# A change to a kernel

A Trainium2 kernel in raw Bass. Each change is traced through the code before it is run; then its result is given, and at the end why.

## The inputs

From the reference program:

~~~python
D_MODEL = 2048
BATCH = 1
SEQ = 256
DEPTH = 2
N_MIXERS = 2
N_META = 16
BLOCK = 128
WINDOW = 128
A_HEAD_DIM = 64
A_Q_HEADS = D_MODEL // A_HEAD_DIM
A_KV_HEADS = A_Q_HEADS // 8
A_GROUP = A_Q_HEADS // A_KV_HEADS
A_WIDTH = A_Q_HEADS * A_HEAD_DIM
A_KV_WIDTH = A_KV_HEADS * A_HEAD_DIM
A_IN = 2 * A_WIDTH + 2 * A_KV_WIDTH
B_HEAD_DIM = 128
B_HEADS = D_MODEL // B_HEAD_DIM
B_WIDTH = B_HEADS * B_HEAD_DIM
B_IN = 4 * B_WIDTH
B_PAD = BLOCK - N_META
N_BUCKETS = 32
MAX_DISTANCE = 128
N_A_LAYERS = (DEPTH + 1) // 2
N_B_LAYERS = DEPTH // 2
DEEPNORM_ALPHA = (2.0 * DEPTH) ** 0.25
DEEPNORM_BETA = (8.0 * DEPTH) ** -0.25
LN_EPS = 1e-5
NEG = -1e30
kernel_name = "hybrid_swa_sink_stickbreak_deepnorm"
_drawn_inputs = setup_inputs
def setup_inputs(seed: int = 0) -> dict:
    key = jax.random.key(seed)
    ks = jax.random.split(key, 10)
    f32 = jnp.float32
    nrm = jax.random.normal
    x = nrm(ks[0], (BATCH, SEQ, D_MODEL), f32)
    meta_tokens = nrm(ks[1], (N_META, D_MODEL), f32)
    rel_bias = 0.5 * nrm(ks[2], (N_BUCKETS, A_Q_HEADS), f32)
    w_in_a = nrm(ks[3], (N_A_LAYERS, D_MODEL, A_IN), f32) * D_MODEL ** -0.5
    sinks_a = 0.5 * nrm(ks[4], (N_A_LAYERS, A_Q_HEADS), f32)
    w_out_a = nrm(ks[5], (N_A_LAYERS, A_WIDTH, D_MODEL), f32) * (A_WIDTH ** -0.5 * DEEPNORM_BETA)
    w_in_b = nrm(ks[6], (N_B_LAYERS, D_MODEL, B_IN), f32) * D_MODEL ** -0.5
    w_out_b = nrm(ks[7], (N_B_LAYERS, B_WIDTH, D_MODEL), f32) * (B_WIDTH ** -0.5 * DEEPNORM_BETA)
    ln_g = 1.0 + 0.02 * nrm(ks[8], (DEPTH, D_MODEL), f32)
    ln_b = 0.02 * nrm(ks[9], (DEPTH, D_MODEL), f32)
    return {"x": x, "meta_tokens": meta_tokens, "rel_bias": rel_bias,
            "w_in_a": w_in_a, "sinks_a": sinks_a, "w_out_a": w_out_a,
            "w_in_b": w_in_b, "w_out_b": w_out_b, "ln_g": ln_g, "ln_b": ln_b}
def setup_inputs(seed=0):
    import zlib
    import numpy as np
    out = dict(_drawn_inputs(seed))
    spreads = {}
    factors = {'rel_bias': 3.276, 'sinks_a': 35.307}
    for name, (base, spread) in spreads.items():
        noise = np.random.default_rng([zlib.crc32(name.encode()), seed]).standard_normal(out[name].shape)
        drawn = base * np.exp(spread * noise) if base else spread * noise
        out[name] = __import__('jax').numpy.asarray(drawn.astype(out[name].dtype))
    for name, factor in factors.items():
        out[name] = (out[name] * factor).astype(out[name].dtype)
    return out
~~~

## The kernel

This version passes the check below. Parts that the changes do not touch are left out, as marked.

~~~python
import numpy as np
import concourse.bass as bass
from concourse import mybir
from contextlib import ExitStack
D = 2048
META = 16
SEQ = 256
T = META + SEQ
BLK = 128
KT = D // 128
HALF = KT // 2
CW = 256
ALPHA = (2.0 * 2) ** 0.25
EPS = 1e-5
NEG = -1e30
A_HD = 64
A_SCALE = A_HD ** -0.5
B_SCALE = 128 ** -0.5
N_BUCKETS = 32
LOC = 384
TAB = LOC + T
SW = 272 + 144 + 16
PT_M, PT_K1, PT_T, PT_K2 = 256, 272, 400, 416
B_K1, B_K2, B_Z = 256, 400, 416
B_Q1, B_Q2 = BLK - META, SEQ - META
SPINS, SPINS_2 = 14, 8
LN_SINGLE = 3
P_K, P_V, P_Q0 = 0, 1, 2
A_ITERS = 8
P_OUT_A = P_Q0 + 2 * A_ITERS
P_B = P_OUT_A + D // CW
B_ITERS = 8
P_OUT_B = P_B + 4 * B_ITERS
N_PAIRS = P_OUT_B + D // CW
N_CHUNKS = 2 * N_PAIRS
RAW_SLOTS = 2
SPLIT_SLOTS = 4
SPINS_0 = 19
WORK = 2 * 2 * D
def trunk(nc, xT, chunks, rel_bias, sinks, onehot, tab_mask, consts, ln_cols, ln_rows, table, out):
    f32, f32r = mybir.dt.float32, mybir.dt.float32r
    ALU, ACT, AX = mybir.AluOpType, mybir.ActivationFunctionType, mybir.AxisListType
    with ExitStack() as ctx:
        def sb(name, shape, dt=f32):
            return ctx.enter_context(nc.sbuf_tensor(name, shape, dt))
        def sem(name):
            return ctx.enter_context(nc.semaphore(name))
# ... lines 48 to 51 left out
        x_hi = sb("x_hi", [128, KT, T], f32r)
        x_lo = sb("x_lo", [128, KT, T], f32r)
        og_hi = sb("og_hi", [128, KT, T], f32r)
        og_lo = sb("og_lo", [128, KT, T], f32r)
        ident = sb("ident", [128, 128])
# ... lines 57 to 59 left out
        neg_ones_r = sb("neg_ones_r", [128, 128], f32r)
        mean_w = sb("mean_w", [128, 128])
        ln_gb = sb("ln_gb", [128, 2, KT])
# ... lines 63 to 67 left out
        small = sb("small", [128, 7, 12])
# ... lines 69 to 71 left out
        work = sb("work", [128, WORK])
        def carve(sizes):
            at, views = 0, {}
            for name, shape in sizes:
                n = int(np.prod(shape))
                v = work[:, at:at + n]
                if len(shape) == 2:
                    v = v.rearrange("p (a b) -> p a b", b=shape[1])
                if len(shape) == 3:
                    v = v.rearrange("p (a b c) -> p a b c", b=shape[1], c=shape[2])
                views[name] = v
                at += n
            assert at <= WORK, (at, WORK)
            return views
# ... lines 86 to 88 left out
        neg_sink = a["neg_sink"]
        setup = carve([("skip", (2 * HALF * CW,)), ("onehot", (TAB,)), ("mask", (TAB,)), ("rel", (N_BUCKETS,)),
                       ("consts", (6, 128)), ("tab", (TAB,)), ("sink", (A_ITERS * 12,))])
        ln = carve([("skip", (3400,)), ("shift", (T,)), ("pair", (T,)), ("c_sum", (T,)), ("sq_sum", (T,)), ("sq", (2, T))])
        ln_m2, ln_var, ln_rstd = (small.rearrange("p a b -> p (a b)")[:, n:n + 3] for n in (8, 12, 16))
        ahead = [x.rearrange("p a b -> p (a b)")[:, HALF * T:HALF * (T + CW)].rearrange("p (k c) -> p k c", c=CW)
                 for x in (x_hi, x_lo)]
        b = carve([("q", (2, SEQ)), ("kT", (2, T)), ("vT", (2, T)), ("V", (2, 384)),
                   ("w", (2, B_Z)), ("sp", (2, B_Z)), ("gate", (2, SEQ)), ("og", (SEQ,))])
        f = carve([("r", (2, D)), ("gb", (2, D))])
        bank = [ctx.enter_context(nc.psum_tensor(f"bank{n}", [128, 512], f32)) for n in range(8)]
# ... lines 100 to 103 left out
        last_acc = (bank[2:4], bank[4:6])
        k_acc_0 = bank[5:7]
        v_acc = bank[2:4]
        B_SLOTS = {(P_B, 1): 0, (P_B + 1, 0): 1, (P_B + 1, 1): 2, (P_B + 2, 0): 3}
        token_mean, token_sq = bank[3][:, 0:3], bank[3][:, 3:6]
        mean_rows, rstd_rows = bank[2][:, 0:T], bank[4][:, 0:T]
        def split_views(P, half):
            at = 2 * half_slot(P) + half
            if isinstance(P, int) and (P, half) == (P_B, 0):
                return ahead
            if isinstance(P, int) and (P, half) in B_SLOTS:
                at = B_SLOTS[P, half]
            return w_hi[:, at, :, :], w_lo[:, at, :, :]
        def scores_at(i, c):
            return bank[6:8] if isinstance(i, int) and i == 0 and c >= 2 else scores
# ... lines 119 to 121 left out
        hi_ready, lo_ready, half_used = sem("hi_ready"), sem("lo_ready"), sem("half_used")
        tile_full = [sem("tile_full0"), sem("tile_full1")]
        tile_free = [sem("tile_free0"), sem("tile_free1")]
# ... lines 125 to 129 left out
        x_hi_ready, x_lo_ready = sem("x_hi_ready"), sem("x_lo_ready")
# ... lines 131 to 140 left out
        pair_sum, mean_ready, shift_ready = sem("pair_sum"), sem("mean_ready"), sem("shift_ready")
        c_ready, c_summed, sq_ready, sq_summed = sem("c_ready"), sem("c_summed"), sem("sq_ready"), sem("sq_summed")
        ln_step, normed, h_offset = sem("ln_step"), sem("normed"), sem("h_offset")
        prepared_rows, rstd_ready, rows_centred = sem("prepared_rows"), sem("rstd_ready"), sem("rows_centred")
        first_step = sem("first_step")
        z_ready, sp_abs, sp_exp, sp_ln = sem("z_ready"), sem("sp_abs"), sem("sp_exp"), sem("sp_ln")
        sp_ready, sp_hi_ready, sp_lo_ready = sem("sp_ready"), sem("sp_hi_ready"), sem("sp_lo_ready")
        tail_ready, vtb_ready, vb_copied = sem("tail_ready"), sem("vtb_ready"), sem("vb_copied")
# ... lines 149 to 152 left out
        PT_A, PV_A, O_A = 2 * 2 * A_ITERS, 4 * A_ITERS, 2 * A_ITERS
        block = ctx.enter_context(nc.Block())
        X_PARTS = ((0, 1), (1, 2), (2, 4), (4, 8), (8, 12), (12, 16))
        X_A, X_EARLY = len(X_PARTS), 3
        KV_PARTS = ((0, 1), (1, 2), (2, 4), (4, 6), (6, 8))
# ... lines 158 to 161 left out
        KV_ORDER = [[0], [1], [2], [3, 4], [5], [6, 7, 8]]
# ... lines 163 to 168 left out
        def kv_step(n):
            return KV_PARTS[n][0] if n < len(KV_PARTS) else HALF + n - len(KV_PARTS)
        @block.sync
        def _(sp):
            def load(n, slot):
                sp.dma_start(raw[:, slot, :, :].rearrange("p t c -> p (t c)"), chunks[n]) \
                  .then_inc(raw_loaded[slot], 16)
            for n, cut in enumerate(X_PARTS):
                if n >= X_EARLY:
                    sp.dma_start(h[:, slice(*cut), :], xT[:, slice(*cut), :]).then_inc(x_loaded[n], 16)
                for m in KV_ORDER[n]:
                    if m < len(KV_PARTS):
# ... lines 181 to 202 left out
        def _(pe):
            mm = nc.tensor.matmul
            def project(P, m_hi, m_lo, cols, x_from=None, between=None, token_major=False, late=None,
                        banks=None, free_at=None):
                for half in range(2):
                    pe.wait_ge(lo_ready, 2 * P + half - 3)
                    hi_part, lo_part = split_views(P, half)
                    order = [(u, k) for u in range(2) for k in range(HALF)]
                    for u, k in order:
                        kt = half * HALF + k
                        if late and (half, u, k) == (1, 0, 4):
                            late()
                        if kt == 0 and not banks:
                            pe.wait_ge(tile_free[u], P if free_at is None else free_at)
                        if x_from and u == 0 and kt in x_from[1]:
                            pe.wait_ge(x_from[0], x_from[1].index(kt) + 1)
                        whi, wlo = hi_part[:, k, :], lo_part[:, k, :]
                        part = slice(u * 128, u * 128 + 128)
                        if token_major:
                            o = acc[u][:, 0:CW]
                            terms = ((m_hi[:, kt, part], whi), (m_lo[:, kt, part], whi),
                                     (m_hi[:, kt, part], wlo))
                        else:
                            o = (banks or acc)[u][:, 0:cols.stop - cols.start]
                            terms = ((whi[:, part], m_hi[:, kt, cols]), (whi[:, part], m_lo[:, kt, cols]),
                                     (wlo[:, part], m_hi[:, kt, cols]))
                        for n, (l, r) in enumerate(terms):
                            last = mm(o, l, r, start=(kt == 0 and n == 0), stop=(kt == KT - 1 and n == 2))
                        if half == 0 and (u, k) == order[-1]:
                            last.then_inc(half_used, 1)
                        if kt == KT - 1:
                            last.then_inc(tile_full[u], 1)
                    if half == 0 and between:
                        between()
            ALL, SEQ_COLS = slice(0, T), slice(META, T)
# ... lines 238 to 248 left out
            def x_arrived(kt):
                if kt in [lo for lo, _ in X_PARTS]:
                    pe.wait_ge(x_lo_ready, [lo for lo, _ in X_PARTS].index(kt) + 1)
# ... lines 252 to 363 left out
            def shift_mean():
                pe.wait_ge(pair_sum, 1)
                mm(bank[2][:, 0:T], mean_w[:], ln["pair"], start=True, stop=True).then_inc(mean_ready, 1)
            project(P_OUT_A + 1, og_hi, og_lo, ALL, between=shift_mean)
            with pe.Fori(1, 3) as j:
                for p in range(2):
                    project(P_OUT_A + 2 * j + p, og_hi, og_lo, ALL)
            project(P_B - 2, og_hi, og_lo, ALL)
            GROUPS = (slice(0, 128), slice(128, 256), slice(T - 128, T))
            def on_tokens(dst, rows, first=False, last=False):
                for n, group in enumerate(GROUPS):
                    m = mm(dst[:, n:n + 1], rows[:, group], mean_w[:, 0:1], start=first and n == 0, stop=last and n == 2)
                return m
            def means():
                pe.wait_ge(c_summed, KT - 2)
                pe.wait_ge(sq_summed, KT - 2)
                mm(mean_rows, mean_w[:], ln["c_sum"], start=True, stop=False)
                on_tokens(token_mean, ln["c_sum"], first=True)
                on_tokens(token_sq, ln["sq_sum"])
            project(P_B - 1, og_hi, og_lo, ALL, late=means)
            pe.wait_ge(tile_free[0], P_B)
            mm(mean_rows, mean_w[:], h[:, KT - 2, :], start=False, stop=False)
            on_tokens(token_mean, h[:, KT - 2, :])
            pe.wait_ge(sq_ready, KT - 1)
            on_tokens(token_sq, ln["sq"][:, 0, :])
            pe.wait_ge(tile_free[1], P_B)
            on_tokens(token_mean, h[:, KT - 1, :])
            pe.wait_ge(sq_ready, KT)
            on_tokens(token_sq, ln["sq"][:, 1, :], last=True).then_inc(mean_ready, 1)
            mm(mean_rows, mean_w[:], h[:, KT - 1, :], start=False, stop=True).then_inc(mean_ready, 1)
            def spin(count):
                for _ in range(count):
                    mm(spin_bank[:, 0:256], ident_r[:], mask_r[:, 0:256], start=True, stop=True)
            pe.wait_ge(consts_ready, 4)
            pe.wait_ge(o_read, O_A)
            spin(SPINS)
            pe.wait_ge(ln_step, 8)
            for n, (cols, at) in enumerate(((slice(0, 128), 0), (slice(128, 144), 0), (slice(144, T), 0))):
                m = mm(rstd_rows[:, cols], ln_rstd[:, n:n + 1].to_broadcast([128, 128]),
                       ident[:, at:at + cols.stop - cols.start], start=True, stop=True)
            m.then_inc(rstd_ready, 1)
            spin(SPINS_2)
            def scores_b(i):
                for u in range(2):
                    pe.wait_ge(tile_free[u], P_B + 4 * i + 2)
                    z, q, k = z_bank[u], b["q"][:, u, :], b["kT"][:, u, :]
                    if u == 0:
                        pe.wait_ge(pt_copied, PT_A + 2 * i)
                    mm(z[:, 0:B_K1], k[:, 0:128], q, start=True, stop=False)
                    mm(z[:, B_K1:B_K2], k[:, 128:256], q[:, B_Q1:SEQ], start=False, stop=False)
                    mm(z[:, B_K2:B_Z], k[:, T - 128:T], q[:, B_Q2:SEQ], start=False, stop=False)
                    mm(z[:, 0:B_Q1], ident_r[:], mask_r[:, 0:B_Q1], start=False, stop=False)
                    mm(z[:, B_K1:B_Z], ident_r[:], mask_r[:, 128:128 + B_Z - B_K1], start=False, stop=True) \
                        .then_inc(z_ready, 1)
# ... lines 418 to 429 left out
            def turn_values(i):
                for u in range(2):
                    pe.wait_ge(tile_free[u], P_B + 4 * i + 3)
                    if u == 0:
                        pe.wait_ge(o_read, O_A + 2 * i)
                    v, o = b["vT"][:, u, :], o_b[u]
                    nc.tensor.transpose(o[:, 0:128], v[:, 0:128], ident[:])
                    nc.tensor.transpose(o[:, 128:256], v[:, 128:256], ident[:])
                    nc.tensor.transpose(o[:, 256:384], v[:, T - 128:T], ident[:]).then_inc(vtb_ready, 1)
            def attend_b(i):
                pe.wait_ge(pt_copied, PT_A + 2 * (i + 1))
# ... lines 441 to 447 left out
            def queries_and_keys_0():
                for half in range(2):
                    for k in range(HALF):
# ... lines 451 to 461 left out
                        if kt == 0:
                            for u in range(2):
                                pe.wait_ge(tile_free[u], P_B)
                            pe.wait_ge(pt_copied, PT_A)
                            pe.wait_ge(x_hi_ready, X_A + 1)
                            for o, whi, wlo, xh, _ in tiles:
                                mm(o, whi, xh, start=True, stop=False)
                                mm(o, wlo, xh, start=False, stop=False)
                        if kt < 2 * LN_SINGLE:
                            pe.wait_ge(x_lo_ready, X_A + kt + 1)
                        elif kt % 2 == 0:
                            pe.wait_ge(x_lo_ready, X_A + LN_SINGLE + kt // 2 + 1)
                        for n, (o, whi, wlo, xh, xl) in enumerate(tiles):
                            if kt:
                                mm(o, whi, xh, start=False, stop=False)
# ... lines 477 to 479 left out
                            if kt == KT - 1:
                                last.then_inc(tile_full[n % 2], 1)
                            if kt == HALF - 1 and n % 2:
                                last.then_inc(half_used, 1)
                            elif kt < HALF - 1 and n == 1:
                                last.then_inc(first_step, 1)
            def body_b(i):
                P = P_B + 4 * i
                if isinstance(i, int):
                    queries_and_keys_0()
                else:
                    project(P, x_hi, x_lo, SEQ_COLS)
                    project(P + 1, x_hi, x_lo, ALL)
                project(P + 2, x_hi, x_lo, ALL, between=lambda: scores_b(i),
                        banks=v_acc_0 if isinstance(i, int) else None)
                def mid():
                    tails(i)
                    turn_values(i)
                project(P + 3, x_hi, x_lo, SEQ_COLS, between=mid)
                attend_b(i)
# ... lines 500 to 502 left out
            def residual_rows():
                pe.wait_ge(h_offset, KT)
                pe.wait_ge(o_read, O_A + KT)
                pe.wait_ge(pt_copied, PT_A + 2 * B_ITERS)
# ... lines 507 to 530 left out
                            last = mm(last_acc[u][P % 2][:, 0:CW], m[:, kt, part], w[:, slot, k, :],
                                      start=(kt == 0 and n == 0), stop=(kt == KT - 1 and n == 2))
                    last.then_inc(last_full, 1)
        def wait_slot_free(eng, P, half):
            if isinstance(P, int) and (P, half) == (P_B, 0):
                return
            if isinstance(P, int) and (P, half) in B_FREE:
                eng.wait_ge(*B_FREE[P, half])
            else:
                eng.wait_ge(half_used if half == 0 else tile_full[1], P - 1)
        B_FREE = {(P_B, 1): (half_used, P_B - 1), (P_B + 1, 0): (tile_full[1], P_B - 1),
                  (P_B + 1, 1): (half_used, P_B), (P_B + 2, 0): (tile_full[1], P_B),
                  (P_B + 3, 0): (tile_full[1], P_B + 2), (P_B + 3, 1): (half_used, P_B + 3)}
        def step_done(eng, n):
            if 2 * n >= HALF:
                eng.wait_ge(*((first_step, 2 * n - HALF + 3) if 2 * n < 2 * HALF - 2 else (half_used, P_B + 1)))
        @block.scalar
        def _(act):
            A = nc.scalar.activation
            for n, cut in enumerate(X_PARTS[:X_EARLY]):
                act.dma_start(h[:, slice(*cut), :], xT[:, slice(*cut), :]).then_inc(x_loaded[n], 16)
            nc.scalar.preload_act_table_set("exp_and_others")
            def split_hi(P, half):
                act.wait_ge(raw_loaded[half], 16 * (P - 1))
                wait_slot_free(act, P, half)
                A(split_views(P, half)[0], raw[:, half, :, :], ACT.Copy).then_inc(hi_ready, 1)
            def evac(P, u, dst, cols, scale=1.0):
                act.wait_ge(tile_full[u], P + 1)
                src = v_acc if isinstance(P, int) and P == P_V else acc
                A(dst, src[u][:, cols], ACT.Copy, scale=scale).then_inc(tile_free[u], 1)
            def x_part(n):
                act.wait_ge(x_loaded[n], 16)
                cut = slice(*X_PARTS[n])
                A(x_hi[:, cut, :], h[:, cut, :], ACT.Copy).then_inc(x_hi_ready, 1)
            def guess_rstd(y, v, ready, at, done):
                act.wait_ge(ready, at)
                A(y, v, ACT.Ln).then_inc(rs_guess, 1)
                act.wait_ge(rs_guess, done + 1)
                A(y, y, ACT.Exp, scale=-0.5).then_inc(rs_guess, 1)
            def kv_part_hi(n):
                act.wait_ge(kv_loaded[n], 16)
# ... lines 572 to 664 left out
            nc.scalar.preload_act_table_set("natural_log_exp_and_others")
            def square(t, u, ready, count):
                act.wait_ge(ready, count)
                if not (isinstance(t, int) and t + u < 2):
                    act.wait_ge(sq_summed, t + u - 1)
                A(ln["sq"][:, u, :], h[:, t + u, :], ACT.Square).then_inc(sq_ready, 1)
            split_hi(P_OUT_A + 2, 0)
            split_hi(P_OUT_A + 2, 1)
            act.wait_ge(mean_ready, 1)
            A(ln["shift"], bank[2][:, 0:T], ACT.Copy, scale=float(D // CW)).then_inc(shift_ready, 1)
            for u in range(2):
                square(0, u, c_ready, u + 1)
            with act.Fori(0, 2) as j:
                for p in range(2):
                    P = P_OUT_A + 1 + 2 * j + p
                    split_hi(P + 2, 0)
                    for u in range(2):
                        square(2 + 4 * j + 2 * p, u, tile_free[u], P + 1)
                    split_hi(P + 2, 1)
            split_hi(P_B - 1, 0)
            for u in range(2):
                square(KT - 6, u, tile_free[u], P_B - 2)
            split_hi(P_B - 1, 1)
            split_hi(P_B, 0)
            split_hi(P_B, 1)
            for u in range(2):
                square(KT - 4, u, tile_free[u], P_B - 1)
            for half in range(2):
                split_hi(P_B + 1, half)
            for u in range(2):
                square(KT - 2, u, tile_free[u], P_B)
            guess_rstd(ln_rstd, ln_var, ln_step, 5, 0)
            for t in range(2 * LN_SINGLE):
                act.wait_ge(normed, t + 1)
                A(x_hi[:, t, :], h[:, t, :], ACT.Identity, bias=ln_gb[:, 1, t:t + 1]).then_inc(x_hi_ready, 1)
            def scaled(n):
                act.wait_ge(normed, n + LN_SINGLE + 1)
                step_done(act, n)
                for t in (2 * n, 2 * n + 1):
                    g, b = ln_gb[:, 0, t:t + 1], ln_gb[:, 1, t:t + 1]
                    A(x_hi[:, t, :], h[:, t, :], ACT.Identity, scale=g, bias=b).then_inc(x_hi_ready, 1)
                    A(h[:, t, :], h[:, t, :], ACT.Identity, scale=g, bias=b).then_inc(h_offset, 1)
            for n in range(LN_SINGLE, KT // 2):
                scaled(n)
                if n == 5:
                    split_hi(P_B + 2, 0)
            for t in range(2 * LN_SINGLE):
                act.wait_ge(x_lo_ready, X_A + t + 1)
                A(h[:, t, :], h[:, t, :], ACT.Identity, bias=ln_gb[:, 1, t:t + 1]).then_inc(h_offset, 1)
            def body_b(i):
                P = P_B + 4 * i
                k_acc = k_acc_0 if isinstance(i, int) else acc
# ... lines 717 to 723 left out
                for u in range(2):
                    act.wait_ge(tile_full[u], P + 2)
                    A(b["kT"][:, u, :], k_acc[u][:, 0:T], ACT.Copy).then_inc(tile_free[u], 1)
                if isinstance(i, int):
                    split_hi(P + 2, 1)
# ... lines 729 to 737 left out
                for n, (z, w) in enumerate(parts):
                    act.wait_ge(sp_abs, 2 * i + n + 1)
                    A(w, w, ACT.Exp, scale=-1.0).then_inc(sp_exp, 1)
                for n, (z, w) in enumerate(parts):
                    act.wait_ge(sp_exp, 2 * i + n + 1)
                    A(w, w, ACT.Ln, bias=1.0).then_inc(sp_ln, 1)
                for u in range(2):
                    act.wait_ge(sp_ready, 2 * i + u + 1)
# ... lines 746 to 786 left out
        def _(dve):
            V = nc.vector
            def split_lo(P, half):
                hi_part, lo_part = split_views(P, half)
                dve.wait_ge(raw_loaded[half], 16 * (P - 1))
                dve.wait_ge(hi_ready, 2 * P + half - 3)
                V.tensor_tensor(lo_part, raw[:, half, :, :], hi_part.bitcast(f32), ALU.subtract) \
                 .then_inc(lo_ready, 1)
# ... lines 795 to 830 left out
            BLOCKS = ((0, 272, 128), (272, 144, 128), (416, 16, 16))
# ... lines 832 to 915 left out
            def residual(P, u, t):
                dve.wait_ge(tile_full[u], P + 1)
                V.scalar_tensor_tensor(h[:, t, :], h[:, t, :], ALPHA, acc[u][:, 0:T], ALU.mult, ALU.add) \
                 .then_inc(tile_free[u], 1)
                dve.wait_ge(tile_free[u], P + 1)
            def shifted(t):
                V.tensor_tensor(h[:, t, :], h[:, t, :], ln["shift"], ALU.subtract).then_inc(c_ready, 1)
                dve.wait_ge(c_ready, t + 1)
                V.tensor_tensor(ln["c_sum"], ln["c_sum"], h[:, t, :], ALU.add).then_inc(c_summed, 1)
                dve.wait_ge(c_summed, t + 1)
            def squared(t, u):
                dve.wait_ge(sq_ready, t + 1)
                V.tensor_tensor(ln["sq_sum"], ln["sq_sum"], ln["sq"][:, u, :], ALU.add).then_inc(sq_summed, 1)
                dve.wait_ge(sq_summed, t + 1)
            def prepared(t):
                V.scalar_tensor_tensor(h[:, t, :], h[:, t, :], ALPHA, ln["shift"], ALU.mult, ALU.subtract) \
                 .then_inc(prepared_rows, 1)
            def combined(P, u, t):
                dve.wait_ge(tile_full[u], P + 1)
                dve.wait_ge(prepared_rows, t - 1)
                V.tensor_tensor(h[:, t, :], h[:, t, :], acc[u][:, 0:T], ALU.add).then_inc(tile_free[u], 1)
            def out_a(P, t, last=False):
                for u in range(2):
                    if last:
                        split_lo(P + 2, u)
                    combined(P, u, t + u)
                    if u == 0 and not last:
                        split_lo(P + 2, 0)
                    dve.wait_ge(tile_free[u], P + 1)
                    V.tensor_tensor(ln["c_sum"], ln["c_sum"], h[:, t + u, :], ALU.add).then_inc(c_summed, 1)
                    dve.wait_ge(c_summed, t + u + 1)
                    prepared(t + 2 + u)
                if not last:
                    split_lo(P + 2, 1)
                for u in range(2):
                    squared(t + u, u)
            V.memset(ln["c_sum"], 0.0).then_inc(ln_step, 1)
            V.memset(ln["sq_sum"], 0.0).then_inc(ln_step, 1)
            dve.wait_ge(ln_step, 2)
            for u in range(2):
                residual(P_OUT_A, u, u)
            V.tensor_tensor(ln["pair"], h[:, 0, :], h[:, 1, :], ALU.add).then_inc(pair_sum, 1)
            split_lo(P_OUT_A + 2, 0)
            split_lo(P_OUT_A + 2, 1)
# ... lines 960 to 963 left out
                prepared(2 + u)
            for u in range(2):
                squared(u, u)
            with dve.Fori(0, 2) as j:
                for p in range(2):
                    out_a(P_OUT_A + 1 + 2 * j + p, 2 + 4 * j + 2 * p)
            out_a(P_B - 3, KT - 6)
            out_a(P_B - 2, KT - 4, last=True)
            for half in range(2):
                split_lo(P_B + 1, half)
            for u in range(2):
                combined(P_B - 1, u, KT - 2 + u)
            def newton(y, v, tmp, step, at):
                V.tensor_tensor(tmp, v, y, ALU.mult).then_inc(step, 1)
                dve.wait_ge(step, at + 1)
                V.scalar_tensor_tensor(tmp, tmp, -0.5, y, ALU.mult, ALU.mult).then_inc(step, 1)
                dve.wait_ge(step, at + 2)
                V.scalar_tensor_tensor(y, tmp, 1.5, y, ALU.add, ALU.mult).then_inc(step, 1)
                dve.wait_ge(step, at + 3)
            dve.wait_ge(mean_ready, 2)
            V.tensor_copy(ln_rstd, token_mean).then_inc(ln_step, 1)
            dve.wait_ge(ln_step, 3)
            V.tensor_tensor(ln_m2, ln_rstd, token_mean, ALU.mult).then_inc(ln_step, 1)
            dve.wait_ge(ln_step, 4)
            V.scalar_tensor_tensor(ln_var, token_sq, EPS, ln_m2, ALU.add, ALU.subtract).then_inc(ln_step, 1)
            def on_pair(row):
                return row.rearrange("p (a t) -> p a t", a=1).to_broadcast([128, 2, T])
            def centre(n):
                hh = h[:, 2 * n:2 * n + 2, :]
                V.tensor_tensor(hh, hh, on_pair(mean_rows), ALU.subtract).then_inc(rows_centred, 1)
            def single(n):
                dve.wait_ge(rows_centred, n + 1)
                for t in (2 * n, 2 * n + 1):
                    V.scalar_tensor_tensor(h[:, t, :], h[:, t, :], ln_gb[:, 0, t:t + 1], rstd_rows,
                                           ALU.mult, ALU.mult).then_inc(normed, 1)
                for t in (2 * n, 2 * n + 1):
                    dve.wait_ge(x_hi_ready, X_A + t + 1)
                    V.scalar_tensor_tensor(x_lo[:, t, :], h[:, t, :], ln_gb[:, 1, t:t + 1],
                                           x_hi[:, t, :].bitcast(f32), ALU.add, ALU.subtract).then_inc(x_lo_ready, 1)
            def scale_rows(n):
                hh = h[:, 2 * n:2 * n + 2, :]
                dve.wait_ge(rows_centred, n + 1)
                V.tensor_tensor(hh, hh, on_pair(rstd_rows), ALU.mult).then_inc(normed, 1)
            def rest(n):
                two = slice(2 * n, 2 * n + 2)
                dve.wait_ge(x_hi_ready, X_A + 2 * n + 2)
                dve.wait_ge(h_offset, 2 * (n + 1 - LN_SINGLE))
                step_done(dve, n)
                V.tensor_tensor(x_lo[:, two, :], h[:, two, :], x_hi[:, two, :].bitcast(f32), ALU.subtract) \
                 .then_inc(x_lo_ready, 1)
            dve.wait_ge(mean_ready, 3)
            centre(0)
            dve.wait_ge(ln_step, 5)
            dve.wait_ge(rs_guess, 2)
            newton(ln_rstd, ln_var, ln_m2, ln_step, 5)
            centre(1)
            dve.wait_ge(rstd_ready, 1)
            single(0)
            single(1)
            for n in range(2, LN_SINGLE):
                centre(n)
                single(n)
            centre(LN_SINGLE)
            scale_rows(LN_SINGLE)
            for n in range(LN_SINGLE, KT // 2):
                if n + 1 < KT // 2:
                    centre(n + 1)
                    scale_rows(n + 1)
                rest(n)
                if n == KT // 2 - 2:
                    split_lo(P_B + 2, 0)
            def body_b(i):
                P = P_B + 4 * i
                ahead = ((3, 1), (4, 0))
                for p, half in ((2, 1), (3, 0)) if isinstance(i, int) else ((2, 0), (2, 1), (3, 0)) + ahead:
                    split_lo(P + p, half)
                parts = [(z_bank[u][:, 0:B_Z], b["w"][:, u, :], b["sp"][:, u, :]) for u in range(2)]
                dve.wait_ge(pt_copied, PT_A + 2 * i)
                for n, (z, w, s) in enumerate(parts):
                    dve.wait_ge(sp_ln, 2 * i + n + 1)
                    V.scalar_tensor_tensor(s, z, 0.0, w, ALU.max, ALU.add).then_inc(sp_ready, 1)
                for u in range(2):
                    dve.wait_ge(sp_hi_ready, 2 * i + u + 1)
                    V.tensor_tensor(sp_lo[:, u, :], b["sp"][:, u, :], sp_hi[:, u, :].bitcast(f32),
                                    ALU.subtract).then_inc(sp_lo_ready, 1)
                v_acc = v_acc_0 if isinstance(i, int) else acc
                for u in range(2):
                    dve.wait_ge(tile_full[u], P + 3)
                    V.tensor_copy(b["vT"][:, u, :], v_acc[u][:, 0:T]).then_inc(tile_free[u], 1)
                if isinstance(i, int):
                    for p, half in ahead:
                        split_lo(P + p, half)
                split_lo(P + 4, 1)
                if not isinstance(i, int):
                    split_lo(P + 5, 0)
                for u in range(2):
                    dve.wait_ge(gateb_exp, 2 * i + u + 1)
                    V.tensor_scalar(b["gate"][:, u, :], b["gate"][:, u, :], 1.0, None, ALU.add) \
                     .then_inc(gateb_den, 1)
                    dve.wait_ge(gateb_den, 4 * i + 2 * u + 1)
                    V.reciprocal(b["gate"][:, u, :], b["gate"][:, u, :]).then_inc(gateb_den, 1)
                    dve.wait_ge(gateb_den, 4 * i + 2 * u + 2)
                    V.tensor_tensor(b["gate"][:, u, :], acc[u][:, 0:SEQ], b["gate"][:, u, :], ALU.mult) \
                     .then_inc(tile_free[u], 1)
                if isinstance(i, int):
                    split_lo(P + 5, 0)
                split_lo(P + 5, 1)
                for u in range(2):
                    dve.wait_ge(pv_done, PV_A + 2 * i + u + 1)
                    dve.wait_ge(tile_free[u], P + 4)
                    dve.wait_ge(og_lo_ready, O_A + 2 * i + u)
                    V.tensor_tensor(b["og"], o_b[u][:, 0:SEQ], b["gate"][:, u, :], ALU.mult).then_inc(o_read, 1)
                    dve.wait_ge(o_read, O_A + 2 * i + u + 1)
                    dve.wait_ge(og_hi_ready, O_A + 2 * i + u + 1)
                    V.tensor_tensor(og_lo[:, 2 * i + u, 0:SEQ], b["og"], og_hi[:, 2 * i + u, 0:SEQ].bitcast(f32),
                                    ALU.subtract).then_inc(og_lo_ready, 1)
# ... lines 1080 to 1089 left out
            with dve.Fori(0, 3) as j:
                for p in range(2):
                    P = P_OUT_B + 2 * j + p
# ... lines 1093 to 1186 left out
def backwards(ap):
    (p, n), (step, count) = ap.ap
    return bass.AP(ap.tensor, ap.offset + step * (count - 1), [[p, n], [-step, count]])
def both(ap, apart):
    (p, n), (step, count) = ap.ap
    return bass.AP(ap.tensor, ap.offset, [[p, n], [apart, 2], [step, count]])
def half_slot(P):
    if isinstance(P, int):
        return P % 2
    return P.guaranteed_mod_val % 2
def ln_gb_at(ln_gb, n, t):
    return ln_gb[:, n, t:t + 1] if isinstance(t, int) else ln_gb[:, n, bass.ds(t, 1)]
# ... lines 1199 to 1202 left out
def kernel(**inputs):
# ... lines 1204 to 1218 left out
    cols = [w_a[:, 2048:2304], w_a[:, 2304:2560], qa[:, 0:CW], qa[:, CW:2 * CW]]
# ... lines 1220 to 1242 left out
    arrays = {
# ... lines 1244 to 1246 left out
        "sinks": np.concatenate([np.tile(sinks[heads[4 * i:4 * i + 4]], 3) for i in range(8)])[None, :],
# ... lines 1248 to 1255 left out
    aps = {k: nc.dram_tensor(k, v.shape, f32, kind="ExternalInput").ap() for k, v in arrays.items()}
    table = nc.dram_tensor("bias_table", (32, TAB), f32, kind="Internal")
    out = nc.dram_tensor("out", (SEQ, D), f32, kind="ExternalOutput").ap()
# ... lines 1259 to 1263 left out
~~~

## The check

Each version is built for the chip and then run in the instruction-level simulator with its race detector on. The run must end, and the outputs must be finite and agree with the reference within bounds. A version can fail by a data race, a semaphore race, a deadlock, NaN or inf, wrong values, a read of memory that it has not written, or a refusal by the build. The simulator fills memory that was never written with NaN and refuses most reads of bytes that still belong to an earlier tile. The race detector takes semaphore waits and drains, with what follows from them, as order. Queue order serves between TensorE's matmuls and transposes, except in the row-tile case below; on another engine it does not order a compute instruction's write after an earlier compute instruction's read, whatever the distance. It also counts as data races, when nothing orders them, two engines on one PSUM bank and 32-partition quadrant, reads included; two matmuls from different row tiles of one tiling mode into one bank and quadrant; and two Pool instructions in which different Q7 cores both read or both write the same 16 partitions, the cores being counted from each operand's start partition. A wait on an engine's compute instruction covers its earlier compute instructions. Most reads of SBUF or PSUM bytes last written under another tensor's name are refused, padding included.

## Change 1, to the kernel above

~~~diff
--- before.py
+++ after.py
@@ -23,8 +23,8 @@
 PT_M, PT_K1, PT_T, PT_K2 = 256, 272, 400, 416
 B_K1, B_K2, B_Z = 256, 400, 416
 B_Q1, B_Q2 = BLK - META, SEQ - META
-SPINS, SPINS_2 = 14, 8
-LN_SINGLE = 3
+SPINS, SPINS_2 = 9, 5
+TOK = T // 4
 P_K, P_V, P_Q0 = 0, 1, 2
 A_ITERS = 8
 P_OUT_A = P_Q0 + 2 * A_ITERS
@@ -89,10 +89,11 @@
         neg_sink = a["neg_sink"]
         setup = carve([("skip", (2 * HALF * CW,)), ("onehot", (TAB,)), ("mask", (TAB,)), ("rel", (N_BUCKETS,)),
                        ("consts", (6, 128)), ("tab", (TAB,)), ("sink", (A_ITERS * 12,))])
-        ln = carve([("skip", (3400,)), ("shift", (T,)), ("pair", (T,)), ("c_sum", (T,)), ("sq_sum", (T,)), ("sq", (2, T))])
-        ln_m2, ln_var, ln_rstd = (small.rearrange("p a b -> p (a b)")[:, n:n + 3] for n in (8, 12, 16))
-        ahead = [x.rearrange("p a b -> p (a b)")[:, HALF * T:HALF * (T + CW)].rearrange("p (k c) -> p k c", c=CW)
-                 for x in (x_hi, x_lo)]
+        ln = carve([("skip", (3400,)), ("shift", (T,)), ("pair", (T,)), ("c_sum", (T,)), ("sq_sum", (T,)), ("sq", (2, T)),
+                    ("m2", (TOK,)), ("var", (TOK,)), ("rstd", (TOK,)), ("tmp", (TOK,))])
+        x_flat = [x.rearrange("p a b -> p (a b)") for x in (x_hi, x_lo)]
+        ahead = [[x[:, n * HALF * T:n * HALF * T + HALF * CW].rearrange("p (k c) -> p k c", c=CW) for x in x_flat]
+                 for n in range(2)]
         b = carve([("q", (2, SEQ)), ("kT", (2, T)), ("vT", (2, T)), ("V", (2, 384)),
                    ("w", (2, B_Z)), ("sp", (2, B_Z)), ("gate", (2, SEQ)), ("og", (SEQ,))])
         f = carve([("r", (2, D)), ("gb", (2, D))])
@@ -104,15 +105,16 @@
         last_acc = (bank[2:4], bank[4:6])
         k_acc_0 = bank[5:7]
         v_acc = bank[2:4]
-        B_SLOTS = {(P_B, 1): 0, (P_B + 1, 0): 1, (P_B + 1, 1): 2, (P_B + 2, 0): 3}
-        token_mean, token_sq = bank[3][:, 0:3], bank[3][:, 3:6]
+        AHEAD = {(P_B - 1, 1): ahead[0], (P_B, 0): ahead[1]}
+        SLOTS = {(P_B, 1): 3, (P_B + 1, 0): 0, (P_B + 1, 1): 1}
+        token_mean, token_sq = bank[3][:, 0:TOK], bank[5][:, 0:TOK]
         mean_rows, rstd_rows = bank[2][:, 0:T], bank[4][:, 0:T]
         def split_views(P, half):
             at = 2 * half_slot(P) + half
-            if isinstance(P, int) and (P, half) == (P_B, 0):
-                return ahead
-            if isinstance(P, int) and (P, half) in B_SLOTS:
-                at = B_SLOTS[P, half]
+            if isinstance(P, int):
+                if (P, half) in AHEAD:
+                    return AHEAD[P, half]
+                at = SLOTS.get((P, half), at)
             return w_hi[:, at, :, :], w_lo[:, at, :, :]
         def scores_at(i, c):
             return bank[6:8] if isinstance(i, int) and i == 0 and c >= 2 else scores
@@ -142,7 +144,7 @@
         c_ready, c_summed, sq_ready, sq_summed = sem("c_ready"), sem("c_summed"), sem("sq_ready"), sem("sq_summed")
         ln_step, normed, h_offset = sem("ln_step"), sem("normed"), sem("h_offset")
         prepared_rows, rstd_ready, rows_centred = sem("prepared_rows"), sem("rstd_ready"), sem("rows_centred")
-        first_step = sem("first_step")
+        first_step, mu_copied = sem("first_step"), sem("mu_copied")
         z_ready, sp_abs, sp_exp, sp_ln = sem("z_ready"), sem("sp_abs"), sem("sp_exp"), sem("sp_ln")
         sp_ready, sp_hi_ready, sp_lo_ready = sem("sp_ready"), sem("sp_hi_ready"), sem("sp_lo_ready")
         tail_ready, vtb_ready, vb_copied = sem("tail_ready"), sem("vtb_ready"), sem("vb_copied")
@@ -369,38 +371,32 @@
                 for p in range(2):
                     project(P_OUT_A + 2 * j + p, og_hi, og_lo, ALL)
             project(P_B - 2, og_hi, og_lo, ALL)
-            GROUPS = (slice(0, 128), slice(128, 256), slice(T - 128, T))
             def on_tokens(dst, rows, first=False, last=False):
-                for n, group in enumerate(GROUPS):
-                    m = mm(dst[:, n:n + 1], rows[:, group], mean_w[:, 0:1], start=first and n == 0, stop=last and n == 2)
+                for g in range(4):
+                    m = mm(dst[32 * g:32 * g + 32, :], mean_w[:, 0:32], rows[:, TOK * g:TOK * (g + 1)],
+                           start=first, stop=last, tile_position=(0, 32 * g))
                 return m
-            def means():
-                pe.wait_ge(c_summed, KT - 2)
-                pe.wait_ge(sq_summed, KT - 2)
-                mm(mean_rows, mean_w[:], ln["c_sum"], start=True, stop=False)
-                on_tokens(token_mean, ln["c_sum"], first=True)
-                on_tokens(token_sq, ln["sq_sum"])
-            project(P_B - 1, og_hi, og_lo, ALL, late=means)
-            pe.wait_ge(tile_free[0], P_B)
-            mm(mean_rows, mean_w[:], h[:, KT - 2, :], start=False, stop=False)
-            on_tokens(token_mean, h[:, KT - 2, :])
-            pe.wait_ge(sq_ready, KT - 1)
-            on_tokens(token_sq, ln["sq"][:, 0, :])
-            pe.wait_ge(tile_free[1], P_B)
-            on_tokens(token_mean, h[:, KT - 1, :])
-            pe.wait_ge(sq_ready, KT)
-            on_tokens(token_sq, ln["sq"][:, 1, :], last=True).then_inc(mean_ready, 1)
-            mm(mean_rows, mean_w[:], h[:, KT - 1, :], start=False, stop=True).then_inc(mean_ready, 1)
             def spin(count):
                 for _ in range(count):
                     mm(spin_bank[:, 0:256], ident_r[:], mask_r[:, 0:256], start=True, stop=True)
+            project(P_B - 1, og_hi, og_lo, ALL)
+            pe.wait_ge(c_summed, KT - 1)
+            mm(mean_rows, mean_w[:], ln["c_sum"], start=True, stop=False)
+            on_tokens(token_mean, ln["c_sum"], first=True)
+            pe.wait_ge(tile_free[1], P_B)
+            on_tokens(token_mean, h[:, KT - 1, :], last=True)
+            mm(mean_rows, mean_w[:], h[:, KT - 1, :], start=False, stop=True).then_inc(mean_ready, 1)
+            pe.wait_ge(sq_summed, KT - 1)
+            on_tokens(token_sq, ln["sq_sum"], first=True)
+            pe.wait_ge(sq_ready, KT)
+            on_tokens(token_sq, ln["sq"][:, 1, :], last=True).then_inc(mean_ready, 1)
             pe.wait_ge(consts_ready, 4)
             pe.wait_ge(o_read, O_A)
             spin(SPINS)
-            pe.wait_ge(ln_step, 8)
-            for n, (cols, at) in enumerate(((slice(0, 128), 0), (slice(128, 144), 0), (slice(144, T), 0))):
-                m = mm(rstd_rows[:, cols], ln_rstd[:, n:n + 1].to_broadcast([128, 128]),
-                       ident[:, at:at + cols.stop - cols.start], start=True, stop=True)
+            pe.wait_ge(ln_step, 7)
+            for g in range(4):
+                m = mm(rstd_rows[:, TOK * g:TOK * (g + 1)], neg_ones_r[32 * g:32 * g + 1, :].bitcast(f32),
+                       ln["rstd"][32 * g:32 * g + 1, :], start=True, stop=True)
             m.then_inc(rstd_ready, 1)
             spin(SPINS_2)
             def scores_b(i):
@@ -467,10 +463,7 @@
                             for o, whi, wlo, xh, _ in tiles:
                                 mm(o, whi, xh, start=True, stop=False)
                                 mm(o, wlo, xh, start=False, stop=False)
-                        if kt < 2 * LN_SINGLE:
-                            pe.wait_ge(x_lo_ready, X_A + kt + 1)
-                        elif kt % 2 == 0:
-                            pe.wait_ge(x_lo_ready, X_A + LN_SINGLE + kt // 2 + 1)
+                        pe.wait_ge(x_lo_ready, X_A + kt + 1)
                         for n, (o, whi, wlo, xh, xl) in enumerate(tiles):
                             if kt:
                                 mm(o, whi, xh, start=False, stop=False)
@@ -531,16 +524,16 @@
                             last = mm(last_acc[u][P % 2][:, 0:CW], m[:, kt, part], w[:, slot, k, :],
                                       start=(kt == 0 and n == 0), stop=(kt == KT - 1 and n == 2))
                     last.then_inc(last_full, 1)
+        FREE = {(P_B, 1): (tile_full[1], P_B - 2), (P_B + 1, 0): (half_used, P_B - 1),
+                (P_B + 1, 1): (tile_full[1], P_B - 1), (P_B + 2, 0): (half_used, P_B + 2),
+                (P_B + 2, 1): (tile_full[1], P_B + 2)}
         def wait_slot_free(eng, P, half):
-            if isinstance(P, int) and (P, half) == (P_B, 0):
+            if isinstance(P, int) and (P, half) in AHEAD:
                 return
-            if isinstance(P, int) and (P, half) in B_FREE:
-                eng.wait_ge(*B_FREE[P, half])
+            if isinstance(P, int) and (P, half) in FREE:
+                eng.wait_ge(*FREE[P, half])
             else:
                 eng.wait_ge(half_used if half == 0 else tile_full[1], P - 1)
-        B_FREE = {(P_B, 1): (half_used, P_B - 1), (P_B + 1, 0): (tile_full[1], P_B - 1),
-                  (P_B + 1, 1): (half_used, P_B), (P_B + 2, 0): (tile_full[1], P_B),
-                  (P_B + 3, 0): (tile_full[1], P_B + 2), (P_B + 3, 1): (half_used, P_B + 3)}
         def step_done(eng, n):
             if 2 * n >= HALF:
                 eng.wait_ge(*((first_step, 2 * n - HALF + 3) if 2 * n < 2 * HALF - 2 else (half_used, P_B + 1)))
@@ -674,43 +667,35 @@
             A(ln["shift"], bank[2][:, 0:T], ACT.Copy, scale=float(D // CW)).then_inc(shift_ready, 1)
             for u in range(2):
                 square(0, u, c_ready, u + 1)
-            with act.Fori(0, 2) as j:
-                for p in range(2):
-                    P = P_OUT_A + 1 + 2 * j + p
-                    split_hi(P + 2, 0)
-                    for u in range(2):
-                        square(2 + 4 * j + 2 * p, u, tile_free[u], P + 1)
+            for n in range(6):
+                P = P_OUT_A + 1 + n
+                split_hi(P + 2, 0)
+                if P == P_B - 2:
+                    split_hi(P_B, 1)
+                for u in range(2):
+                    square(2 + 2 * n, u, tile_free[u], P + 1)
+                if P < P_B - 2:
                     split_hi(P + 2, 1)
-            split_hi(P_B - 1, 0)
-            for u in range(2):
-                square(KT - 6, u, tile_free[u], P_B - 2)
-            split_hi(P_B - 1, 1)
-            split_hi(P_B, 0)
-            split_hi(P_B, 1)
-            for u in range(2):
-                square(KT - 4, u, tile_free[u], P_B - 1)
             for half in range(2):
                 split_hi(P_B + 1, half)
             for u in range(2):
                 square(KT - 2, u, tile_free[u], P_B)
-            guess_rstd(ln_rstd, ln_var, ln_step, 5, 0)
-            for t in range(2 * LN_SINGLE):
-                act.wait_ge(normed, t + 1)
-                A(x_hi[:, t, :], h[:, t, :], ACT.Identity, bias=ln_gb[:, 1, t:t + 1]).then_inc(x_hi_ready, 1)
-            def scaled(n):
-                act.wait_ge(normed, n + LN_SINGLE + 1)
+            guess_rstd(ln["rstd"], ln["var"], ln_step, 4, 0)
+            def offset(n):
+                for t in (2 * n, 2 * n + 1):
+                    act.wait_ge(x_lo_ready, X_A + t + 1)
+                    A(h[:, t, :], h[:, t, :], ACT.Identity, bias=ln_gb[:, 1, t:t + 1]).then_inc(h_offset, 1)
+            for n in range(KT // 2):
                 step_done(act, n)
                 for t in (2 * n, 2 * n + 1):
-                    g, b = ln_gb[:, 0, t:t + 1], ln_gb[:, 1, t:t + 1]
-                    A(x_hi[:, t, :], h[:, t, :], ACT.Identity, scale=g, bias=b).then_inc(x_hi_ready, 1)
-                    A(h[:, t, :], h[:, t, :], ACT.Identity, scale=g, bias=b).then_inc(h_offset, 1)
-            for n in range(LN_SINGLE, KT // 2):
-                scaled(n)
+                    act.wait_ge(normed, t + 1)
+                    A(x_hi[:, t, :], h[:, t, :], ACT.Identity, bias=ln_gb[:, 1, t:t + 1]).then_inc(x_hi_ready, 1)
                 if n == 5:
                     split_hi(P_B + 2, 0)
-            for t in range(2 * LN_SINGLE):
-                act.wait_ge(x_lo_ready, X_A + t + 1)
-                A(h[:, t, :], h[:, t, :], ACT.Identity, bias=ln_gb[:, 1, t:t + 1]).then_inc(h_offset, 1)
+                elif n >= 2:
+                    offset(n - 2)
+            for n in (3, 6, 7):
+                offset(n)
             def body_b(i):
                 P = P_B + 4 * i
                 k_acc = k_acc_0 if isinstance(i, int) else acc
@@ -934,18 +919,20 @@
                 dve.wait_ge(tile_full[u], P + 1)
                 dve.wait_ge(prepared_rows, t - 1)
                 V.tensor_tensor(h[:, t, :], h[:, t, :], acc[u][:, 0:T], ALU.add).then_inc(tile_free[u], 1)
-            def out_a(P, t, last=False):
-                for u in range(2):
-                    if last:
-                        split_lo(P + 2, u)
+            def out_a(P, t):
+                if P == P_B - 2:
+                    split_lo(P_B, 0)
+                for u in range(2):
                     combined(P, u, t + u)
-                    if u == 0 and not last:
+                    if u == 0 and P < P_B - 2:
                         split_lo(P + 2, 0)
                     dve.wait_ge(tile_free[u], P + 1)
                     V.tensor_tensor(ln["c_sum"], ln["c_sum"], h[:, t + u, :], ALU.add).then_inc(c_summed, 1)
                     dve.wait_ge(c_summed, t + u + 1)
                     prepared(t + 2 + u)
-                if not last:
+                    if u == 0 and P == P_B - 2:
+                        split_lo(P_B, 1)
+                if P < P_B - 2:
                     split_lo(P + 2, 1)
                 for u in range(2):
                     squared(t + u, u)
@@ -964,71 +951,55 @@
                 prepared(2 + u)
             for u in range(2):
                 squared(u, u)
-            with dve.Fori(0, 2) as j:
-                for p in range(2):
-                    out_a(P_OUT_A + 1 + 2 * j + p, 2 + 4 * j + 2 * p)
-            out_a(P_B - 3, KT - 6)
-            out_a(P_B - 2, KT - 4, last=True)
+            for n in range(6):
+                out_a(P_OUT_A + 1 + n, 2 + 2 * n)
             for half in range(2):
                 split_lo(P_B + 1, half)
-            for u in range(2):
-                combined(P_B - 1, u, KT - 2 + u)
-            def newton(y, v, tmp, step, at):
+            combined(P_B - 1, 0, KT - 2)
+            dve.wait_ge(tile_free[0], P_B)
+            V.tensor_tensor(ln["c_sum"], ln["c_sum"], h[:, KT - 2, :], ALU.add).then_inc(c_summed, 1)
+            squared(KT - 2, 0)
+            combined(P_B - 1, 1, KT - 1)
+            def newton(y, v, tmp, step, at, sign=1):
                 V.tensor_tensor(tmp, v, y, ALU.mult).then_inc(step, 1)
                 dve.wait_ge(step, at + 1)
-                V.scalar_tensor_tensor(tmp, tmp, -0.5, y, ALU.mult, ALU.mult).then_inc(step, 1)
+                V.scalar_tensor_tensor(tmp, tmp, -0.5 * sign, y, ALU.mult, ALU.mult).then_inc(step, 1)
                 dve.wait_ge(step, at + 2)
-                V.scalar_tensor_tensor(y, tmp, 1.5, y, ALU.add, ALU.mult).then_inc(step, 1)
+                V.scalar_tensor_tensor(y, tmp, 1.5 * sign, y, ALU.add, ALU.mult).then_inc(step, 1)
                 dve.wait_ge(step, at + 3)
             dve.wait_ge(mean_ready, 2)
-            V.tensor_copy(ln_rstd, token_mean).then_inc(ln_step, 1)
+            V.tensor_copy(ln["tmp"], token_mean).then_inc(mu_copied, 1)
+            dve.wait_ge(mu_copied, 1)
+            V.tensor_tensor(ln["m2"], ln["tmp"], ln["tmp"], ALU.mult).then_inc(ln_step, 1)
             dve.wait_ge(ln_step, 3)
-            V.tensor_tensor(ln_m2, ln_rstd, token_mean, ALU.mult).then_inc(ln_step, 1)
-            dve.wait_ge(ln_step, 4)
-            V.scalar_tensor_tensor(ln_var, token_sq, EPS, ln_m2, ALU.add, ALU.subtract).then_inc(ln_step, 1)
+            dve.wait_ge(mean_ready, 3)
+            V.scalar_tensor_tensor(ln["var"], token_sq, EPS, ln["m2"], ALU.add, ALU.subtract).then_inc(ln_step, 1)
             def on_pair(row):
                 return row.rearrange("p (a t) -> p a t", a=1).to_broadcast([128, 2, T])
             def centre(n):
                 hh = h[:, 2 * n:2 * n + 2, :]
                 V.tensor_tensor(hh, hh, on_pair(mean_rows), ALU.subtract).then_inc(rows_centred, 1)
-            def single(n):
+            def scaled(n):
                 dve.wait_ge(rows_centred, n + 1)
                 for t in (2 * n, 2 * n + 1):
                     V.scalar_tensor_tensor(h[:, t, :], h[:, t, :], ln_gb[:, 0, t:t + 1], rstd_rows,
                                            ALU.mult, ALU.mult).then_inc(normed, 1)
+            def rest(n):
+                step_done(dve, n)
                 for t in (2 * n, 2 * n + 1):
                     dve.wait_ge(x_hi_ready, X_A + t + 1)
                     V.scalar_tensor_tensor(x_lo[:, t, :], h[:, t, :], ln_gb[:, 1, t:t + 1],
                                            x_hi[:, t, :].bitcast(f32), ALU.add, ALU.subtract).then_inc(x_lo_ready, 1)
-            def scale_rows(n):
-                hh = h[:, 2 * n:2 * n + 2, :]
-                dve.wait_ge(rows_centred, n + 1)
-                V.tensor_tensor(hh, hh, on_pair(rstd_rows), ALU.mult).then_inc(normed, 1)
-            def rest(n):
-                two = slice(2 * n, 2 * n + 2)
-                dve.wait_ge(x_hi_ready, X_A + 2 * n + 2)
-                dve.wait_ge(h_offset, 2 * (n + 1 - LN_SINGLE))
-                step_done(dve, n)
-                V.tensor_tensor(x_lo[:, two, :], h[:, two, :], x_hi[:, two, :].bitcast(f32), ALU.subtract) \
-                 .then_inc(x_lo_ready, 1)
-            dve.wait_ge(mean_ready, 3)
             centre(0)
-            dve.wait_ge(ln_step, 5)
+            dve.wait_ge(ln_step, 4)
             dve.wait_ge(rs_guess, 2)
-            newton(ln_rstd, ln_var, ln_m2, ln_step, 5)
+            newton(ln["rstd"], ln["var"], ln["tmp"], ln_step, 4, sign=-1)
             centre(1)
             dve.wait_ge(rstd_ready, 1)
-            single(0)
-            single(1)
-            for n in range(2, LN_SINGLE):
-                centre(n)
-                single(n)
-            centre(LN_SINGLE)
-            scale_rows(LN_SINGLE)
-            for n in range(LN_SINGLE, KT // 2):
-                if n + 1 < KT // 2:
-                    centre(n + 1)
-                    scale_rows(n + 1)
+            for n in range(KT // 2):
+                scaled(n)
+                if n + 2 < KT // 2:
+                    centre(n + 2)
                 rest(n)
                 if n == KT // 2 - 2:
                     split_lo(P_B + 2, 0)
~~~

### Trace

1. The hunks in order.
- Constants: `SPINS` 9 and 5, `LN_SINGLE` removed, `TOK = T // 4` = 68.
- `ln` gains `m2`, `var`, `rstd`, `tmp` of 68 columns in `work`; `ahead` becomes two views, at k-tile 0 and k-tile 8 of `x_hi`/`x_lo`.
- `AHEAD` and `SLOTS` replace `B_SLOTS`; `token_mean` is in bank 3, `token_sq` in bank 5.
- New semaphore `mu_copied`.
- TensorE statistics: `on_tokens` becomes four column tiles, `means` is removed, the rstd broadcast becomes four one-partition matmuls into bank 4.
- `queries_and_keys_0` waits on `x_lo_ready` at every `kt`.
- `FREE` replaces `B_FREE`.
- ScalarE: unrolled loop of six splits and squares, new `offset`.
- VectorE: `out_a` reordered, `c_sum` and `sq_sum` take row 14, `newton` gets a sign, new `scaled` and `rest`.

2. Constants and space. P_OUT_A = 18, P_B = 26, X_A = 6. `ln` needs 3400 + 6·272 + 4·68 = 5304 of 8192 words. `ahead[0]` covers words 0..2047 of `x_flat`, rows 0 to 7. `ahead[1]` covers 2176..4223, rows 8 to 15, inside 4352.

3. Does the split count hold? TensorE waits `lo_ready >= 2P + half - 3` and `split_lo` waits `hi_ready` at the same number, so each split must appear once and in order. The ScalarE loop runs P = 19..24:
- P = 19: (21,0), (21,1).
- P = 23: (25,0), (25,1).
- P = 24: (26,0), then `split_hi(P_B, 1)`.
- After the loop: (27,0), (27,1), later (28,0), (28,1).

VectorE `out_a` gives the same sequence: P = 24 issues (26,0) first and (26,1) after u = 0. The counts agree.

4. Slots. The default is `2*(P%2) + half`.
- (25,0): slot 2.
- (25,1): `ahead[0]`. Writing it waits on no slot semaphore. Its last readers are the mixer-A projections, already covered by ScalarE's `tile_full[1] >= 23` wait before (24,1).
- (26,1): slot 3, last used by (23,1); it waits `tile_full[1] >= 24`, the end of project 23.
- (27,0): slot 0, last used by (24,0); `half_used >= 25` is the first half of project 24.
- (27,1): slot 1, last used by (24,1); `tile_full[1] >= 25` closes it.

TensorE's `project(25)` takes its views from the same `split_views`. The overwrite of `x_hi` rows 0 to 7 comes after `normed`, hence after `rstd_ready`, which follows project 25 on TensorE.

5. Slots of pair 28. `split_hi(28,0)` goes to default slot 0, which holds (27,0), and waits `half_used >= 28`. That count comes from `queries_and_keys_0` at `kt == 7`, with n = 1 and n = 3 giving 27 and 28 if `tiles` has four entries; those lines are left out. `kt = 7` needs `x_lo_ready >= 14`, from `rest(3)`. `rest(3)` needs `x_hi` row 7, which ScalarE writes at n = 3, before the split at n = 5. No cycle forms.

Then `split_hi(28,1)` goes to slot 1 and waits `tile_full[1] >= 28`, reached at `kt == 15`. (29,0) waits the default `half_used >= 28` for slot 2, last used by (25,0). (29,1) waits `tile_full[1] >= 28` for slot 3, last used by (26,1). Each reader is done by its count.

6. Statistics waits. `c_summed` reaches 14 after `out_a(24)` and 15 with the new add of row 14; TensorE waits `KT - 1` = 15. `sq_summed` reaches 15 through `squared(14, 0)`, which needs `sq_ready >= 15` from `square(14, 0)`, which waits `tile_free[0] >= 26` and `sq_summed >= 13`. All are issued earlier on their queues. The new `c_sum` add follows `dve.wait_ge(c_summed, 14)` inside `out_a`. `mean_ready` is 1 from `shift_mean`, 2 after `mean_rows`, 3 after `token_sq`, as VectorE expects.

7. PSUM flags in `on_tokens`. Each `g` writes partitions 32g..32g+31 with `start=first`. The Trainium skill, "PSUM — Partial Sum Buffer", states that a first matmul clears bits only for its bank and the quadrants it writes, and that groups in different quadrants are independent. `token_mean` and `token_sq` are now in separate banks, so neither clears the other. These four are column tiles on disjoint partitions, which may share a bank. VectorE reads bank 3 after `mean_ready >= 2` while TensorE writes bank 5. Whether bank 5 is `acc` or `spin_bank` is in lines left out.

8. The `ln_step` count: memsets 1 and 2, `m2` 3, `var` 4, `newton` 5, 6, 7. ScalarE waits 4 and TensorE waits 7. With `sign=-1`, tmp = 0.5·v·y², y = (tmp − 1.5)·y, the negative of the Newton step. Multiplied by `neg_ones_r`, it is positive again. `ln["tmp"]` is read by the `m2` instruction and rewritten in `newton` after `dve.wait_ge(ln_step, 4)`, which orders the two.

9. The rstd broadcast. For each `g` the operands are `neg_ones_r[32 * g:32 * g + 1, :]` and `ln["rstd"][32 * g:32 * g + 1, :]`, so the contraction is one partition, starting at 0, 32, 64 and 96. The Trainium skill, "TensorE: Matmul & The Clock Gate", states that the row position of a tile follows the operands' start partition and that matmuls in distinct row groups run concurrently. These are therefore four row tiles of one mode.

The outputs are `rstd_rows[:, 0:68]`, `[68:136]`, `[136:204]` and `[204:272]`. All lie in `bank[4]`, all on 128 partitions, so every quadrant is shared. Does anything order them? The loop body is the `mm` alone; `pe.wait_ge(ln_step, 7)` stands before the loop and `m.then_inc(rstd_ready, 1)` after it. Queue order does not serve across row tiles under the check. The PSUM page adds that disjoint columns in one bank and quadrant still collide. The matmuls at g = 0 and g = 1 form a bank conflict on every schedule.

10. Normalisation. `normed` counts once per row, and ScalarE waits `t + 1`. `x_lo_ready` counts once per row, matching `X_A + kt + 1`. `centre(n + 2)` precedes `scaled(n + 2)`. `offset` runs for 0, 1, 2 (n = 2, 3, 4), 4, 5 (n = 6, 7), then 3, 6, 7: sixteen increments, equal to `KT`. Each waits `x_lo_ready` for its row before rewriting `h`. `step_done` at n = 4, 5, 6 waits `first_step` 3, 5, 7: row 8 holds k = 0, 1 of `ahead[1]`, row 9 holds k = 1, 2, and k = 2 is done at count 3. `kt = 2` needs only `rest(1)`.

11. Forecast. Counts, slots and signs close where printed. Start partitions 0, 32, 64, 96 are legal tile positions, so a build refusal is possible but has no printed cause. The fault of step 9 does not depend on timing and is reached before any output is compared. The run is expected to fail with a data race between row-tile matmuls in bank 4.

Verdict before the run: it fails with a data race (chance of passing: 6 in 100).

### Result

The version failed with a data race.

~~~text
PsumBankConflict: PSUM bank conflict (core 0): PE WRITE(bank4) and the earlier PE WRITE(bank4) both use PSUM bank 4, partitions 0-31, and nothing orders them: the earlier instruction is PE instruction #3128 and engine PE is only synchronized with PE instructions through #3118. PSUM collision: two Tensor Engine matmuls from different row tiles (stationary operands at SBUF partitions 0 and 32, tiling mode 32x128) write the same PSUM bank quadrant (partitions 0-127 and 0-127) without ordering. The PE array runs different row tiles of one tiling mode concurrently; on trn2 this is NRT error 1004 (PSUM_COLLISION) at 4 or more fp32 columns per matmul and silently wrong sums at 1-2 columns.
Prior Instruction I-2252 :  PE Matmult wait:S[ln_step]>=7 out=[dt.float32@bank4_set:[[512, 128], [1, 68]]] in=[dt.float32@work_set+5168:[[8192, 1], [1, 68]], dt.float32@neg_ones_r_set:[[128, 1], [1, 128]]] start_tensor_calc=True stop_tensor_calc=True tile_size=(32, 128) tile_position=(0, 0) 
Current Instruction I-2253 :  PE Matmult out=[dt.float32@bank4_set+68:[[512, 128], [1, 68]]] in=[dt.float32@work_set+267312:[[8192, 1], [1, 68]], dt.float32@neg_ones_r_set+4096:[[128, 1], [1, 128]]] start_tensor_calc=True stop_tensor_calc=True tile_size=(32, 128) tile_position=(32, 0) 
~~~

## Trying a fix

Step 9 already found this fault. The prior I-2252 is its g = 0 matmul, `tile_position=(0, 0)`; the current I-2253 is g = 1 at `(32, 0)`. Both write bank4, at columns 0 and 68. A repair can order every adjacent pair, keeping the one-partition broadcast.

~~~diff
--- before.py
+++ after.py
@@ -145,5 +145,5 @@
         ln_step, normed, h_offset = sem("ln_step"), sem("normed"), sem("h_offset")
         prepared_rows, rstd_ready, rows_centred = sem("prepared_rows"), sem("rstd_ready"), sem("rows_centred")
-        first_step, mu_copied = sem("first_step"), sem("mu_copied")
+        first_step, mu_copied, rstd_part = sem("first_step"), sem("mu_copied"), sem("rstd_part")
         z_ready, sp_abs, sp_exp, sp_ln = sem("z_ready"), sem("sp_abs"), sem("sp_exp"), sem("sp_ln")
         sp_ready, sp_hi_ready, sp_lo_ready = sem("sp_ready"), sem("sp_hi_ready"), sem("sp_lo_ready")
@@ -398,4 +398,7 @@
                 m = mm(rstd_rows[:, TOK * g:TOK * (g + 1)], neg_ones_r[32 * g:32 * g + 1, :].bitcast(f32),
                        ln["rstd"][32 * g:32 * g + 1, :], start=True, stop=True)
+                if g < 3:
+                    m.then_inc(rstd_part, 1)
+                    pe.wait_ge(rstd_part, g + 1)
             m.then_inc(rstd_ready, 1)
             spin(SPINS_2)
~~~

TensorE waits for the completion of g = 0, 1 and 2 before the next row tile starts, so no two share bank 4 unordered. `rstd_part` is new and counts 1, 2, 3 outside any loop; `rstd_ready` still counts 1, after g = 3. The statistics matmuls are column tiles and need no such wait. What remains is a fault hidden behind this one, in the normalisation or in slots whose lines are left out; the printed counts close. Chance of passing: 79 in 100.

The patched version passed the check.

The pass confirms that the waits on `rstd_part` order the four row tiles and that no other fault of the change shows in the check; it was not run on a chip. This cures the fault: each later tile starts only after the earlier one has completed, and all four share bank 4, so no wait is spare. It gives up the overlap of these four matmuls and keeps the rest of the change. The printed code shows no second place to mend.

## Why change 1 failed

The rule is in the message and in the Trainium skill, "PSUM — Partial Sum Buffer": different row tiles must not access one bank at the same time, and software has to order them. Before the change, the matmuls into `rstd_rows` contracted over 128 partitions from partition 0, so they were not row tiles and queue order served.

A chip would be harmed: that page reports error 1004 at 4 or more fp32 columns per matmul, and these write 68 (not run on a chip).

The trace in hindsight. Step 9 decided it, and its finding holds.

The result settles the doubt of step 11: the build accepted the tile positions. Step 5 rested on `tiles` having four entries, step 7 on which bank `acc` and `spin_bank` use, both left out; step 4 leaned on unprinted mixer-A code for the last readers of `ahead[0]`. The patched version leaves those slots, waits and bank 5 as the change set them, and it passed, so the check finds no fault there.

To carry over. When a change slices matmul operands at partitions 0, 32, 64 or 96 with a short contraction, treat the matmuls as concurrent row tiles and check whether their outputs share a PSUM bank and quadrant. Disjoint columns and TensorE queue order do not separate them.
